# A change to a kernel

A Trainium2 kernel in Tile. Each change is traced through the code before it is run; then its result is given, and at the end why.

## The inputs

From the reference program:

~~~python
D_MODEL = 2048
BATCH = 1
SEQ = 256
DEPTH = 1
D_MIX = D_MODEL
D_SSD = D_MIX // 2
SSD_HEAD_DIM = 64
SSD_HEADS = D_SSD // SSD_HEAD_DIM
SSD_GROUPS = 2
SSD_HEADS_PER_GROUP = SSD_HEADS // SSD_GROUPS
SSD_STATE = 128
SSD_CONV = 5
SSD_CHUNK = 128
SSD_CONV_DIM = D_SSD + 2 * SSD_GROUPS * SSD_STATE
D_POOL = D_MIX - D_SSD
POOL_WINDOWS = (2, 4, 8, 16)
POOL_GROUPS = len(POOL_WINDOWS)
POOL_GROUP_DIM = D_POOL // POOL_GROUPS
D_IN_PROJ = D_SSD + SSD_CONV_DIM + 2 * SSD_HEADS + D_POOL
D_FF = 5632
FFN_CONV = 3
D_PLE = 256
EPS = 1e-6
kernel_name = "hybrid_ssd_pool_convglu_encoder_block"
F32 = jnp.float32
_drawn_inputs = setup_inputs
def setup_inputs(seed: int = 0) -> dict:
    key = jax.random.key(seed)
    ks = jax.random.split(key, 24)
    nrm = lambda k, shape, s: jax.random.normal(k, shape, F32) * s
    gain = lambda k: 1.0 + 0.02 * jax.random.normal(k, (DEPTH, D_MODEL), F32)
    dt0 = jnp.exp(jax.random.uniform(ks[6], (DEPTH, 2, SSD_HEADS), F32,
                                     np.log(1e-3).astype(np.float32), np.log(1e-1).astype(np.float32)))
    dt_bias = dt0 + jnp.log(-jnp.expm1(-dt0))
    return {
        "x": jax.random.normal(ks[0], (BATCH, SEQ, D_MODEL), F32),
        "p": jax.random.normal(ks[1], (DEPTH, BATCH, SEQ, D_PLE), F32),
        "mix_norm_pre": gain(ks[2]),
        "mix_norm_post": gain(ks[3]),
        "w_in": nrm(ks[4], (DEPTH, D_MODEL, D_IN_PROJ), D_MODEL ** -0.5),
        "ssd_conv_w": nrm(ks[5], (DEPTH, SSD_CONV, SSD_CONV_DIM), SSD_CONV ** -0.5),
        "ssd_conv_b": nrm(ks[7], (DEPTH, SSD_CONV_DIM), 0.02),
        "ssd_dt_bias": dt_bias,
        "ssd_a_log": jnp.log(jax.random.uniform(ks[8], (DEPTH, 2, SSD_HEADS), F32, 1.0, 16.0)),
        "ssd_d": 1.0 + 0.1 * jax.random.normal(ks[9], (DEPTH, SSD_HEADS), F32),
        "ssd_norm": 1.0 + 0.02 * jax.random.normal(ks[10], (DEPTH, D_SSD), F32),
        "pool_w": nrm(ks[11], (DEPTH, POOL_GROUPS, POOL_GROUP_DIM, POOL_GROUP_DIM), POOL_GROUP_DIM ** -0.5),
        "pool_scale": 1.0 + 0.1 * jax.random.normal(ks[12], (DEPTH, D_POOL), F32),
        "w_out": nrm(ks[13], (DEPTH, D_MIX, D_MODEL), D_MIX ** -0.5),
        "ffn_norm_pre": gain(ks[14]),
        "ffn_norm_post": gain(ks[15]),
        "w_ffn_up": nrm(ks[16], (DEPTH, D_MODEL, 2 * D_FF), D_MODEL ** -0.5),
        "ffn_conv_w": nrm(ks[17], (DEPTH, FFN_CONV, D_FF), FFN_CONV ** -0.5),
        "ffn_conv_b": nrm(ks[18], (DEPTH, D_FF), 0.02),
        "w_ffn_down": nrm(ks[19], (DEPTH, D_FF, D_MODEL), D_FF ** -0.5),
        "ple_norm_pre": gain(ks[20]),
        "w_ple_gate": nrm(ks[21], (DEPTH, D_MODEL, D_MODEL), D_MODEL ** -0.5),
        "w_ple": nrm(ks[22], (DEPTH, D_PLE, D_MODEL), D_PLE ** -0.5),
        "ple_norm_post": gain(ks[23]),
    }
def setup_inputs(seed=0):
    import zlib
    import numpy as np
    out = dict(_drawn_inputs(seed))
    spreads = {}
    factors = {'mix_norm_pre': 2.885,
     'mix_norm_post': 4.029,
     'ssd_conv_b': 3.502,
     'ssd_norm': 5.457,
     'ffn_norm_pre': 3.78,
     'ffn_norm_post': 18.029,
     'ffn_conv_b': 5.53,
     'ple_norm_pre': 32.761,
     'ple_norm_post': 91.025,
     'ssd_d': 25.444}
    for name, (base, spread) in spreads.items():
        noise = np.random.default_rng([zlib.crc32(name.encode()), seed]).standard_normal(out[name].shape)
        drawn = base * np.exp(spread * noise) if base else spread * noise
        out[name] = __import__('jax').numpy.asarray(drawn.astype(out[name].dtype))
    for name, factor in factors.items():
        out[name] = (out[name] * factor).astype(out[name].dtype)
    return out
~~~

## The kernel

This version passes the check below. Parts that the changes do not touch are left out, as marked.

~~~python
from contextlib import ExitStack, contextmanager, nullcontext
import numpy as np
import concourse.bacc as bacc
import concourse.bass as bass
import concourse.tile as tile
from concourse import mybir
from concourse.bass_utils import run_bass_kernel_spmd
from concourse.masks import make_identity
F32 = mybir.dt.float32
F32R = mybir.dt.float32r
AF = mybir.ActivationFunctionType
ALU = mybir.AluOpType
ORDERED = (mybir.EngineType.Activation, mybir.EngineType.DVE, mybir.EngineType.SP)
P = 128
L = 256
D = 2048
NK = D // P
DSSD = 1024
H = 16
# ... lines 20 to 31 left out
V_MIX, V_SCW, V_SCB, V_SN, V_PS, V_FN = 0, 16, 76, 88, 96, 104
# ... lines 33 to 41 left out
def build(nc, a, out):
# ... lines 43 to 46 left out
    with tile.TileContext(nc) as tc, \
            tc.tile_pool(name="const", bufs=1) as cp, \
            tc.tile_pool(name="weights", bufs=1) as wp, \
            tc.tile_pool(name="pages", bufs=1) as gp, \
            tc.tile_pool(name="small", bufs=1) as sp, \
            tc.tile_pool(name="dram", bufs=1, space=bass.MemoryType.DRAM) as dp, \
            ExitStack() as early, \
            tc.tile_pool(name="pmain", bufs=6, space=bass.MemoryType.PSUM) as pm, \
            tc.tile_pool(name="pmisc", bufs=2, space=bass.MemoryType.PSUM) as pc:
        def ins(r):
            return getattr(r, "ins", r)
        def page(name, dtype=F32):
            return gp.tile([P, 2048], dtype, tag="pg", bufs=13, name=name)
        def mid(name, dtype=F32):
            return gp.tile([P, 1024], dtype, tag="mid", bufs=3, name=name)
        def tiny(name, n=2):
            return sp.tile([P, n], F32, tag="tiny", bufs=40, name=name)
        def main(name):
            return [pm.tile([P, 512], F32, tag="main", name=f"{name}_{i}") for i in range(2)]
        def misc(name):
            return pc.tile([P, 512], F32, tag="misc", name=name)
        def mm(o, lhsT, rhs, start, stop):
            last["pe"] = ins(nc.tensor.matmul(o, lhsT, rhs, start=start, stop=stop, skip_group_check=True))
        ep = early.enter_context(tc.tile_pool(name="early", bufs=1))
        mhalf = cp.tile([P, 4], F32, name="mhalf")
        nc.gpsimd.memset(mhalf, -0.5)
        ident = cp.tile([P, P], F32, name="ident")
        make_identity(nc, ident)
        r0 = wp.tile([P, 2048], F32, tag="raw", bufs=3, name="dtur0")
# ... lines 76 to 79 left out
        acc, acc2 = [main(f"dtu{t}") for t in range(2)], main("dtu2")
# ... lines 81 to 83 left out
        xt = [ep.tile([P, V_SCW + L], F32, name="xt0")] + [page(f"xt{i}") for i in (1, 2)]
# ... lines 85 to 90 left out
        def x_part(k):
            return xt[0][:, V_SCW:] if k == 0 else xt[1 + k // 9][:, (k - 1) % 8 * L:((k - 1) % 8 + 1) * L]
        def xload(k0, k1):
            c = ((k0 - 1) % 8) * L
            last["dma"] = load(xt[1 + k0 // 9][:, c:c + (k1 - k0) * L],
                               a["x_cols"][:, V_SCW + k0 * L:V_SCW + k1 * L])
        last["dma"] = load(xt[0], a["x_cols"][:, :V_SCW + L])
        dtb, alog, dsk = small[:, :32], small[:, 32:64], small[:, 64:80]
        mask = small[:, 80:592].rearrange("p (m f) -> p m f", m=4)
        low, among, four = small[:64, 592:593], small[:64, 593:597], small[:64, 597:601]
        def vec(i):
            return xt[0][:, i:i + 1] if i < V_SCW else vt[:, i - V_SCW:i - V_SCW + 1]
        spare, ready = {}, {}
        def weight_pair(name):
            w = wp.tile([P, 2112], F32R, tag="w", bufs=5, name=f"{name}w")
            return w[:, :1056], w[:, 1056:]
        def split(name, src, nel, cuts=()):
            if name in ready:
                return ready.pop(name)
            if name in spare:
                hi, lo = spare.pop(name)
            else:
                hi, lo = weight_pair(name)
            for c0, c1 in zip((0, *cuts), (*cuts, nel)):
                s = slice(c0, c1)
# ... lines 116 to 119 left out
        def raw(name, src=None):
            r = wp.tile([P, 2048], F32, tag="raw", bufs=3, name=name)
# ... lines 122 to 124 left out
        class Panel:
            def __init__(self, name, nk=NK):
                self.hi = [page(f"{name}h{i}", F32R) for i in range(0, nk, 8)]
                self.lo = [page(f"{name}l{i}", F32R) for i in range(0, nk, 8)]
            def __call__(self, k):
                s = slice((k % 8) * L, (k % 8 + 1) * L)
                return self.hi[k // 8][:, s], self.lo[k // 8][:, s]
        class Pairs:
            def __init__(self, name):
                self.pages = [page(f"{name}{i}", F32R) for i in range(0, NK, 4)]
# ... lines 135 to 139 left out
        def put(dst, src, scale):
            hi, lo = dst
            return (ins(nc.scalar.activation(hi, src, AF.Identity, scale=scale)),
                    ins(nc.vector.scalar_tensor_tensor(lo, src, scale, hi.bitcast(F32),
                                                       op0=ALU.mult, op1=ALU.subtract)))
        LOW_LAST = (0, 2), (1,)
        IN_ORDER = ('dn1',)
        work = []
        chain = {}
        @contextmanager
        def in_order():
            block = nc.cur_bb.bb.instructions
            seen = {i.name for i in block}
            yield
# ... lines 154 to 161 left out
        def aside():
            for job in (work.pop(0) if work else ()):
                job()
        def columns(acc):
            c = 0
            for o in acc:
                yield o, c
                c += o.shape[-1]
        def block_sums(name, w, c0, k, held):
            pg = []
            def fetch():
                r = page(f"{name}b{c0}_{k}")
                pg.append(r)
                load(r, w[c0 // 1024, k // 2])
            def add():
                add_blocks(pg[0])
                if held:
                    sums_[name, c0, k] = pg[0], True
            def store():
                if not held:
                    t = dp.tile([P, 2048], F32, tag=f"{name}s{c0}_{k}", bufs=1, name=f"{name}s{c0}_{k}")
                    nc.gpsimd.dma_start(t, pg[0])
                    sums_[name, c0, k] = t, False
# ... lines 185 to 191 stand in the diff
            yield from block_adds(r)
            t = dp.tile([P, 2048], F32, tag=f"wos{c}_{k}", bufs=1, name=f"wos{c}_{k}")
            nc.gpsimd.dma_start(t, r)
            sums_["wo", c * 1024, k] = t, False
        APART = ("dn",)
        def block_adds(r, t=None):
            v = r.rearrange("p (b c) -> p b c", b=4)
            s = v if t is None else t.rearrange("p (b c) -> p b c", b=4)
            for n, (i, a, b) in enumerate(((1, v, 0), (0, v, 3), (3, s, 1), (2, s, 3))):
                nc.vector.tensor_add(s[:, i], v[:, i], a[:, b])
                if n == 1:
                    yield
        def add_blocks(r, t=None):
            for _ in block_adds(r, t):
                pass
        def seven_products(name, stage, w, k0, c0, a_, acc, alt, start, stop):
            if (stage, c0, k0) in sums_:
# ... lines 209 to 211 left out
                if not held:
                    t = lp.tile([P, 2048], F32, tag="own", bufs=1, name=f"{name}t") if name == "gt18" else page(f"{name}t")
                    last["dma"] = load(t, sums_[stage, c0, k0][0], not name.startswith((*IN_ORDER, "gt18")))
            else:
                r = t = raw(f"{name}r", w[c0 // 1024, k0 // 2])
                if stage in APART:
                    t = page(f"{name}t")
# ... lines 219 to 232 left out
        def combine(name, acc, alt, cut):
            m = [mid(f"{name}v{i}") for i in range(2)]
            p1, s16, s165, s167 = (m[i // 2][:, i % 2 * 512:(i % 2 + 1) * 512] for i in range(4))
            add, sub = nc.vector.tensor_add, nc.vector.tensor_sub
            nc.scalar.copy(p1, alt[0])
            sub(s16, p1, alt[3])
            add(acc[0][0], acc[0][0], p1)
            add(s165, alt[1], s16)
            sub(acc[0][1], acc[0][1], s165)
            add(s167, alt[2], s16)
            add(acc[1][0], acc[1][0], s167)
            add(s165, alt[2], s165)
# ... lines 245 to 250 left out
        def token_major(name, w, c0, ks, get, acc, tail=1, fast=(), alt=None, sums=None, at=()):
            group, held, nu = [], [], len(ks) // 2
            for u in range(nu):
# ... lines 254 to 256 left out
                if u in fast:
                    if u == fast[0]:
                        alt = alt + [misc(f"{name}s{i}") for i in (2, 3)]
                    seven_products(f"{name}{k0}", name[:2], w, k0, c0, sums(k0), acc, alt, u == fast[0], u == fast[-1])
                    continue
                r = None if f"{name}{k0}_0" in ready else raw(f"{name}r{k0}", w[c0 // 1024, k0 // 2])
                for j in range(2):
                    group.append((k0 + j, *split(f"{name}{k0}_{j}", r and r[:, j * 1024:(j + 1) * 1024], 1024)))
# ... lines 265 to 271 left out
                else:
                    order = [(0, o, g, q) for o in columns(acc[0]) for g in group for q in range(3)]
                    held.extend(group)
# ... lines 275 to 299 left out
        def rms(name, parts, scale, n=1):
            base = EPS
            for i, q in enumerate(parts):
                m = tiny(f"{name}m{i}", n)
                nc.gpsimd.tensor_scalar(m, q, scale, base, op0=ALU.mult, op1=ALU.add)
# ... lines 305 to 308 left out
        def panel_part(name, pan, src, vcol, k0, k1):
            first = None
            for k in range(k0, k1, 2):
                ps = misc(f"{name}t{k}")
                for j in range(2):
                    for t in range(2):
                        nc.tensor.transpose(ps[:, (2 * j + t) * P:(2 * j + t + 1) * P],
                                            src[t][:, (k + j) * P:(k + j + 1) * P], ident)
                for j in range(2):
                    done = put(pan(k + j), ps[:, j * L:(j + 1) * L], vec(vcol + k + j))
                    first = first or done
            return first
        def row_rstd(name, src):
            r = []
            for t in range(2):
                q = tiny(f"{name}q{t}", 1)
                junk = page(f"{name}j{t}")
                nc.scalar.activation(junk, src[t], AF.Square, accum_out=q)
                r.append(rms(f"{name}{t}", [q], 1.0 / D))
            return r
        def along_tokens(name, r):
            rb = sp.tile([P, L], F32, tag="rb", bufs=1, name=name)
            ps = misc(f"{name}p")
            for t in range(2):
                w = mid(f"{name}w{t}")
                nc.vector.tensor_copy(w[:, :P], r[t][:, 0:1].to_broadcast([P, P]))
                mm(ps[:, t * P:(t + 1) * P], w[:, :P], ident, True, True)
            nc.vector.tensor_copy(rb, ps[:, :L])
            return rb
        hn = Pairs("hn")
        def x_panel(k0, k1):
            for k in range(k0, k1):
                done = put(hn(k), x_part(k), vec(V_MIX + k))
            return done
# ... lines 343 to 346 left out
        for u in range(0, NK, 2):
            r = [wp.tile([P, 2048], F32, tag="raw", bufs=3, name=f"dtur{u}") if u else r0, page(f"dtur{u + 1}")]
# ... lines 349 to 380 left out
                           [(t, q, (n,)) for qs in LOW_LAST for n in range(3) for q in qs for t in range(2)] if k < 3 else
                           [(t, q) for t in range(2) for q in (0, 2, 1)] if k > NK - 3 else
                           [(t, q) for qs in LOW_LAST for t in range(2) for q in qs]):
                    part(*a_)
        with tc.issue_after(half[0]), tc.issue_after(half[1]):
# ... lines 386 to 391 stand in the diff
            seg_w = seg_w.rearrange("p (a q s) -> p a q s", a=4, q=4)
            seg_x = page("seg_x", F32R)
            nc.scalar.activation(seg_x[64:], xs_[0][64:], AF.Copy, scale=0.0)
            seg_x = seg_x.rearrange("p (a i l) -> p a i l", a=4, i=4)
            for a_ in range(4):
                nc.scalar.activation(seg_w[:32, a_], four[:32].unsqueeze(2).to_broadcast([32, 4, P]), AF.Copy,
                                     scale=-1.0)
                nc.scalar.copy(seg_x[32:64, a_], among[32:].unsqueeze(2).to_broadcast([32, 4, P]))
            aneg = ep.tile([P, 32], F32, name="aneg")
            nc.scalar.activation(aneg, alog, AF.Exp)
            nc.gpsimd.tensor_scalar(aneg, aneg, -1.0, None, op0=ALU.mult)
            pt = page("pt")[:, :512].rearrange("p (k t) -> p k t", k=2)
# ... lines 404 to 408 left out
        pmat = page("pmat")
        load(pmat, a["pool_matrix"])
        poolw = page("poolw")
        load(poolw, a["pool_w_"])
        dt = ep.tile([P, 2, 32], F32, name="dt")
        ut = page("u")
        for t in range(2):
            nc.vector.scalar_tensor_tensor(dt[:, t, :], acc[t][0][:, :32], rx[t], dtb, op0=ALU.mult, op1=ALU.add)
            nc.scalar.activation(ut[:, t * 1024:t * 1024 + 320], acc[t][0][:, 32:352], AF.Identity, scale=rx[t])
            nc.vector.tensor_scalar(ut[:, t * 1024 + 320:t * 1024 + 672], acc[t][1][:, :352], rx[t], None,
# ... lines 419 to 424 stand in the diff
        nc.vector.tensor_tensor(e1, e1, dtf, op=ALU.min)
        nc.scalar.activation(e1, e1, AF.Exp)
        nc.vector.tensor_scalar(e2, e1, 2.0, None, op0=ALU.add)
        nc.vector.reciprocal(e2, e2)
        nc.vector.tensor_mul(e1, e1, e2)
        nc.vector.tensor_mul(e2, e1, e1)
        nc.vector.tensor_scalar(e3, e2, 1.0 / 15.0, None, op0=ALU.mult)
        for c in (13, 11, 9, 7, 5, 3):
            nc.vector.scalar_tensor_tensor(e3, e3, 1.0 / c, e2, op0=ALU.add, op1=ALU.mult)
        nc.vector.scalar_tensor_tensor(e3, e3, 1.0, e1, op0=ALU.add, op1=ALU.mult)
        nc.vector.tensor_scalar(e3, e3, 2.0, None, op0=ALU.mult)
        nc.vector.scalar_tensor_tensor(dtf, dtf, 0.0, e3, op0=ALU.max, op1=ALU.add)
        da = ep.tile([P, 2, 32], F32, name="da")
        da4 = ep.tile([P, 2, 2, 4, H], F32, name="da4")
        nc.vector.tensor_tensor(da, dt, aneg.unsqueeze(1).to_broadcast([P, 2, 32]), op=ALU.mult)
        for d in range(2):
# ... lines 441 to 455 stand in the diff
                   mask[:, 3 * (a_ % 2), :], True, True)
            yield
            hi, c = page("seg_h", F32R)[:64, :512], page("seg_c")[:64, :512]
# ... lines 459 to 464 stand in the diff
                nc.scalar.activation(seg_x[:32, :, i, :], c4[:32], AF.Copy, scale=among[:32, i:i + 1])
# ... lines 466 to 474 stand in the diff
            for d in range(2):
                mm(ps[d], seg_w[:, 2 * t + d, q], seg_x[:, 2 * t + d].rearrange("p i l -> p (i l)"), True, True)
            yield
            e = ee[t][:, q * 512:(q + 1) * 512]
# ... lines 479 to 486 stand in the diff
        def pool_mix(g):
# ... lines 488 to 493 stand in the diff
                    mm(ps[:, c * L + t0:c * L + t1],
                       ut[:, s * 1024 + g * 256 + c * P:s * 1024 + g * 256 + (c + 1) * P],
                       pmat[:, (2 * g + s) * L + t0:(2 * g + s) * L + t1], s == 0, s == 1)
            yield
            c = slice(g * 512, (g + 1) * 512)
# ... lines 499 to 513 stand in the diff
                    wh, wl = (v[:, c * 256 + d * P:c * 256 + (d + 1) * P] for v in pw[g])
# ... lines 515 to 520 stand in the diff
                nc.scalar.activation(hi, o, AF.Identity, scale=v)
# ... lines 522 to 536 stand in the diff
                og = ps[:, s * L + (1 - s) * P:s * L + (2 - s) * P]
                for d in range(2):
# ... lines 539 to 556 stand in the diff
            w0 = V_SCW + 4 * slab + 2 * i
            for f in range(2):
                nc.scalar.copy(sc[:, f * L:(f + 1) * L], acc[f][:, L:])
            yield
# ... lines 561 to 566 stand in the diff
            for f in range(2):
                s = slice(f * L, (f + 1) * L)
                nc.scalar.activation(out[:, s], sc[:, s], AF.Identity, bias=vec(V_SCB + 4 * slab + 2 * i + f),
                                     scale=vec(w0 + 24 + f))
            yield
            for f in range(2):
                o, x_ = (v[:, f * L:(f + 1) * L] for v in (out, sc))
                for j in (0, 1, 3, 4):
                    d = j - 2
                    lo, hi = max(0, -d), L - max(0, d)
                    nc.vector.scalar_tensor_tensor(o[:, lo:hi], x_[:, lo + d:hi + d], vec(w0 + 12 * j + f),
                                                   o[:, lo:hi], op0=ALU.mult, op1=ALU.add)
                yield
# ... lines 580 to 612 stand in the diff
            pd = misc(f"yd{t}{g}")
            for h in range(8):
# ... lines 615 to 638 stand in the diff
            for g in list(going):
# ... lines 640 to 647 stand in the diff
        pieces += [(f"z{2 * u}", w_z[0, u], j) for u in range(NK // 2) for j in range(2)]
        fetched = {}
        def next_piece():
            if not pieces:
                return
            name, src, j = pieces.pop(0)
            if j == 0:
                fetched["raw"] = raw(f"{name}r", src)
            ready[f"{name}_{j}"] = split(f"{name}_{j}", fetched["raw"][:, j * 1024:(j + 1) * 1024], 1024)
# ... lines 657 to 661 left out
            start(n)
        zacc = []
        with in_order():
            for _ in range(5):
                next_piece()
# ... lines 667 to 687 stand in the diff
                go_on()
        assert not (work or pieces or begin or ready)
        zt = page("zt")
        rz = [tiny(f"rz{t}", 3) for t in range(2)]
        for t in range(2):
            nc.gpsimd.tensor_scalar(rz[t][:, 0:1], rx[t], 0.5, None, op0=ALU.mult)
            nc.gpsimd.tensor_mul(rz[t][:, 1:2], rz[t][:, 0:1], rz[t][:, 0:1])
            nc.gpsimd.tensor_scalar(rz[t][:, 1:2], rz[t][:, 1:2], 2.0 / DSSD, None, op0=ALU.mult)
# ... lines 696 to 698 left out
            for g in range(2):
                yg = ys[:, g * 512:(g + 1) * 512]
                zg = zs[:, g * 512:(g + 1) * 512]
                nc.scalar.activation(zg, zacc[t][g], AF.Tanh, scale=rz[t][:, 0:1])
                nc.vector.scalar_tensor_tensor(zg, zg, 1.0, zacc[t][g], op0=ALU.add, op1=ALU.mult)
# ... lines 704 to 706 left out
            nc.gpsimd.tensor_scalar(r, r, rz[t][:, 0:1], None, op0=ALU.mult)
            for g in range(2):
                yg = ys[:, g * 512:(g + 1) * 512]
                nc.vector.tensor_scalar(yg, yg, r[:, g:g + 1], None, op0=ALU.mult)
        cat.hi[0], cat.lo[0] = page("cath0", F32R), page("catl0", F32R)
        def job(f, *args):
            return lambda: f(*args)
        def y_turn(k):
            ps = misc(f"yt{k}")
            for j in range(2):
                for t in range(2):
                    nc.tensor.transpose(ps[:, (2 * j + t) * P:(2 * j + t + 1) * P],
# ... lines 719 to 725 stand in the diff
            return g
        def pair_sums(name, s, o, a11, a21, a12, a22):
            s1, s2, s3, s4 = (s[:, i * P:(i + 1) * P] for i in range(4))
            nc.vector.tensor_sub(s1, a22, a21)
            nc.vector.tensor_sub(s3, a11, a21)
# ... lines 731 to 737 left out
        class Sums:
            def __init__(self, name, pan):
                self.name, self.pan, self.pages, self.got = name, pan, [], {}
            def __call__(self, k):
                if k not in self.got:
                    n = len(self.got)
                    if n % 2 == 0:
                        self.pages.append(page(f"{self.name}p{k}", F32R))
                    s = mid(f"{self.name}s{k}")
                    c = slice((k % 8) * L, (k % 8 + 2) * L)
# ... lines 748 to 754 left out
        def sublayer(name, w, ks, get, gain, h, vnext, panel=Panel, fast=((), ()), sums=None, at=(), row=None, then=()):
            mg = []
            sq = [[], []]
            for half in range(2):
                alt = main(f"{name}s{half}") if fast[half] and half == 0 else []
                acc = [main(f"{name}a{half}{t}") for t in range(2)]
                if fast[half]:
                    alt += main(f"{name}s{half}") if half else []
                token_major(f"{name}{half}", w, half * 1024, ks[half], get, acc, 1, fast[half], alt, sums, at if half else ())
                mg.append(page(f"{name}m{half}"))
                for t in range(2):
                    for n in range(2):
                        q = tiny(f"{name}q{t}{half}{n}", 1)
                        m = mg[half][:, t * 1024 + n * 512:t * 1024 + (n + 1) * 512]
                        junk = sp.tile([P, 512], F32, tag="junk", bufs=1, name=f"{name}j{t}{half}{n}")
                        c = slice(half * 1024 + n * 512, half * 1024 + (n + 1) * 512)
                        b = acc[t][n]
                        if row:
                            nc.scalar.activation(junk, b, AF.Square, scale=row[t], accum_out=q)
                            nc.vector.scalar_tensor_tensor(m, b, row[t], gain[:, c], op0=ALU.mult, op1=ALU.mult)
# ... lines 775 to 777 left out
                        sq[t].append(q)
            r = [rms(f"{name}{t}", sq[t], 1.0 / D) for t in range(2)]
            pan = panel(f"{name}x")
            for c in range(4):
                s = slice(c * 512, (c + 1) * 512)
                for t in range(2):
                    m = mg[c // 2][:, t * 1024 + c % 2 * 512:t * 1024 + (c % 2 + 1) * 512]
                    nc.vector.scalar_tensor_tensor(h[t][:, s], m, r[t], h[t][:, s],
                                                   op0=ALU.mult, op1=ALU.add)
# ... lines 787 to 790 left out
        def ple(half):
            pl = page(f"pl{half}")
            acc = [main(f"ple{half}{t}") for t in range(2)]
            token_major(f"ple{half}", w_ple, half * 1024, [0, 1], lambda k: (pth[:, k, :], ptl[:, k, :]), acc)
            for t in range(2):
                for n in range(2):
                    nc.scalar.activation(pl[:, t * 1024 + n * 512:t * 1024 + (n + 1) * 512], acc[t][n],
                                         AF.Copy, scale=0.5)
            return pl
        early.close()
        lp = early.enter_context(tc.tile_pool(name="late", bufs=1))
        h = [page(f"h{t}") for t in range(2)]
        for t in range(2):
            load(h[t], x[t * P:(t + 1) * P, :])
        hf = sublayer("wo", w_out, (list(range(8, 16)) + list(range(8)), [8,9,10,11,12,13,0,1,2,3,14,15,4,5,6,7]), cat, gload("gmix", a["mix_norm_post"][0]), h,
# ... lines 806 to 808 left out
        def norms_row():
            rb = sp.tile([P, L], F32, tag="rb", bufs=1, name="rfb")
            ps = misc("rfbp")
            w = sp.tile([P, 512], F32, tag="junk", bufs=1, name="rfbw")
            def spread():
                for t in range(2):
                    nc.vector.tensor_copy(w[:, t * P:(t + 1) * P], rf[t][:, 0:1].to_broadcast([P, P]))
# ... lines 816 to 819 left out
            def take():
                nc.vector.tensor_copy(rb, ps[:, :L])
                slab["rfb"] = rb
            return spread, turn, take
        h_kept = []
        for t in range(2):
            h_kept.append(dp.tile([P, D], F32, tag=f"h{t}", bufs=1, name=f"h_kept{t}"))
# ... lines 827 to 837 left out
        for i, w_ in enumerate(which[2:] + which[:2]):
            fetch, add, store = block_sums(*w_, i >= len(which) - 2)
# ... lines 840 to 857 left out
        def own_place(k):
            n = OWN.index(k)
            if n < 3:
                if n == 2:
                    return lp.tile([P, 1024], F32R, name=f"hd{k}")
                if n == 0:
                    own_pages.append(lp.tile([P, 2048], F32R, tag="own", bufs=1, name="hd"))
# ... lines 865 to 870 left out
        def hid_sums_jobs(k):
            o = []
            def make():
                o.append(lp.tile([P, 1024], F32R, tag="hs", bufs=2, name=f"he{k}"))
# ... lines 875 to 886 left out
        parts, slab = [], {}
# ... lines 888 to 1147 left out
~~~

## The check

Each version is built for the chip and then run in the instruction-level simulator with its race detector on. The run must end, and the outputs must be finite and agree with the reference within bounds. A version can fail by a data race, a semaphore race, a deadlock, NaN or inf, wrong values, a read of memory that it has not written, or a refusal by the build. The simulator fills memory that was never written with NaN and refuses most reads of bytes that still belong to an earlier tile. Tile gives a tile its slot at its first write; tiles of one tag take their slots in the order in which the code first writes them, while other ready work may be reordered; a deadlock over slots is found when the kernel is built.

## Change 1, to the kernel above

~~~diff
--- before.py
+++ after.py
@@ -185,7 +185,7 @@
             return fetch, add, store
         early_raw = {}
         def early_fetch(c, k):
-            early_raw[c, k] = page(f"wob{c}_{k}") if c else ep.tile([P, 2048], F32, tag="wob", bufs=1, name=f"wob{c}_{k}")
+            early_raw[c, k] = page(f"wob{c}_{k}") if (c, k) == (0, 2) else ep.tile([P, 2048], F32, tag="wob", bufs=1, name=f"wob{c}_{k}")
             load(early_raw[c, k], w_out[c, k // 2])
         def early_add(c, k):
             r = early_raw.pop((c, k))
@@ -386,6 +386,7 @@
             xs_ = [page(f"x{t}") for t in range(2)]
             for t in range(2):
                 load(xs_[t], x[t * P:(t + 1) * P, :])
+            early_fetch(0, 0)
             rx = row_rstd("rx", xs_)
             seg_w = page("seg_w", F32R)
             nc.scalar.activation(seg_w[64:], xs_[0][64:], AF.Copy, scale=0.0)
@@ -419,6 +420,10 @@
                                     op0=ALU.mult)
             nc.scalar.activation(ut[:, t * 1024 + 672:(t + 1) * 1024], acc2[t][:, :352], AF.Identity, scale=rx[t])
         rxb = along_tokens("rxb", rx)
+        early_fetch(0, 2)
+        list(early_add(0, 0))
+        list(early_add(0, 2))
+        early_fetch(1, 0)
         dtf = dt.rearrange("p t h -> p (t h)")
         e1, e2, e3 = (ep.tile([P, 64], F32, name=f"sp{i}") for i in range(3))
         nc.vector.tensor_scalar(e1, dtf, -1.0, None, op0=ALU.mult)
@@ -441,15 +446,28 @@
             nc.vector.tensor_scalar(da4[:, :, d], da[:, :, d * H:(d + 1) * H].unsqueeze(2).to_broadcast([P, 2, 4, H]),
                                     1.0 - 2.0 * d, None, op0=ALU.mult)
         dec = ep.tile([P, 4, H], F32, name="dec")
+        room, done = {"misc": 2, "mid": 3, "main": 3, "wob": 1}, set()
+        def take(kind, n=1):
+            while room[kind] < n:
+                yield
+            room[kind] -= n
+        def give(kind, n=1):
+            room[kind] += n
+        def after(*names):
+            while not done.issuperset(names):
+                yield
         def decays():
+            yield from take("misc")
             dps = misc("dps")
             for i, (m, t, d) in enumerate(((2, 0, 0), (3, 1, 1), (0, 1, 0), (1, 0, 1))):
                 mm(dps[:, i * H:(i + 1) * H], mask[:, m, :], da[:, t, d * H:(d + 1) * H], True, True)
             yield
             nc.scalar.activation(dec.rearrange("p a h -> p (a h)"), dps[:, :64], AF.Exp)
+            give("misc")
             for d in range(2):
                 nc.gpsimd.tensor_mul(dec[:, d, :], dec[:, d, :], dt[:, d, d * H:(d + 1) * H])
         def seg_sums():
+            yield from take("misc")
             cps = misc("cps")
             for a_ in range(4):
                 mm(cps[:64, a_ * P:(a_ + 1) * P], da4[:, a_ // 2, a_ % 2].rearrange("p r h -> p (r h)"),
@@ -459,6 +477,7 @@
             nc.scalar.copy(hi, cps[:64, :])
             yield
             nc.vector.scalar_tensor_tensor(c, hi.bitcast(F32), low, cps[:64, :], op0=ALU.mult, op1=ALU.add)
+            give("misc")
             yield
             c4 = c.rearrange("p (a l) -> p a l", a=4)
             for i in range(4):
@@ -466,9 +485,12 @@
             yield
             for i in range(4):
                 nc.scalar.activation(seg_w[32:64, :, i, :], c4[32:], AF.Copy, scale=four[32:, i:i + 1])
+            done.add("sums")
         ee = {}
         def seg(i):
             t, q = divmod(i, 4)
+            yield from after("sums")
+            yield from take("main")
             if q == 0:
                 ee[t] = page(f"E{t}")
             ps = main(f"seg{i}")
@@ -479,8 +501,10 @@
             nc.scalar.copy(e, ps[0])
             yield
             nc.vector.tensor_tensor(e, ps[1], e, op=ALU.min)
+            give("main")
             yield
             nc.scalar.activation(e, e, AF.Exp)
+            done.add(f"seg{i}")
         cat = Panel.__new__(Panel)
         cat.hi, cat.lo = [None, None], [None, None]
         mixes, pw = [], {}
@@ -488,6 +512,7 @@
             if g == 0:
                 mixes.extend((page("mixh", F32R), page("mixl", F32R)))
             mixh, mixl = mixes
+            yield from take("misc")
             ps = misc(f"mx{g}")
             for c in range(2):
                 for s, (t0, t1) in enumerate(((0, P + 8), (P - 8, L))):
@@ -499,15 +524,20 @@
             nc.scalar.copy(mixh[:, c], ps)
             yield
             nc.vector.tensor_sub(mixl[:, c], ps, mixh[:, c].bitcast(F32))
+            give("misc")
+            done.add(f"mix{g}")
         def pool_map(g):
             if g == 0:
                 cat.hi[1], cat.lo[1] = page("cath1", F32R), page("catl1", F32R)
+            yield from take("mid")
             o, w = mid(f"pwp{g}", F32R), poolw[:, g * 512:(g + 1) * 512]
             pw[g] = o[:, :512], o[:, 512:]
             nc.scalar.copy(pw[g][0], w)
             yield
             nc.vector.tensor_sub(pw[g][1], w, pw[g][0].bitcast(F32))
             yield
+            yield from after(f"mix{g}")
+            yield from take("misc")
             ps = misc(f"pw{g}")
             for d in range(2):
                 for c in range(2):
@@ -515,6 +545,7 @@
                     xh, xl = (v[:, (2 * g + c) * L:(2 * g + c + 1) * L] for v in mixes)
                     for q, (ww, xx) in enumerate(((wh, xh), (wh, xl), (wl, xh))):
                         mm(ps[:, d * L:(d + 1) * L], ww, xx, d == 0 and c == 0 and q == 0, c == 1 and q == 2)
+            give("mid")
             yield
             parts = [(cat(8 + 2 * g + d), ps[:, d * L:(d + 1) * L], vec(V_PS + 2 * g + d)) for d in range(2)]
             for (hi, lo), o, v in parts:
@@ -522,15 +553,20 @@
             yield
             for (hi, lo), o, v in parts:
                 nc.vector.scalar_tensor_tensor(lo, o, v, hi.bitcast(F32), op0=ALU.mult, op1=ALU.subtract)
+            give("misc")
         cbm = page("cbm")[:, :1536].rearrange("p (m g s l) -> p m g s l", m=3, g=2, s=2)
         xs = page("xs")
         conved = {}
         def cb(g):
+            yield from after("cv2")
             cv = conved[2]
+            yield from take("misc")
             ps = misc(f"cb{g}")
             for s in range(2):
                 mm(ps[:, s * L:(s + 1) * L], cv[:, g * L + s * P:g * L + (s + 1) * P],
                    cv[:, (2 + g) * L:(3 + g) * L], True, True)
+            if g == 1:
+                give("mid")
             yield
             for s in range(2):
                 dg = ps[:, s * L + s * P:s * L + (s + 1) * P]
@@ -539,18 +575,25 @@
                     nc.vector.scalar_tensor_tensor(cbm[:, d, g, s, :], dg, 0.25, mask[:, d, :],
                                                    op0=ALU.mult, op1=ALU.mult)
                 nc.scalar.activation(cbm[:, 2, g, s, :], og, AF.Copy, scale=0.25)
+            give("misc")
+            done.add(f"cb{g}")
         def xs_turn(slab):
-            cv, pss = conved[slab], []
+            yield from after(f"cv{slab}")
+            yield from take("main")
+            cv, pss = conved[slab], main(f"xt{slab}")
             for t in range(2):
-                ps = misc(f"xt{slab}{t}")
-                pss.append(ps)
                 for f in range(4):
-                    nc.tensor.transpose(ps[:, f * P:(f + 1) * P], cv[:, f * L + t * P:f * L + (t + 1) * P], ident)
+                    nc.tensor.transpose(pss[t][:, f * P:(f + 1) * P], cv[:, f * L + t * P:f * L + (t + 1) * P], ident)
+            give("mid")
             yield
             for t, ps in enumerate(pss):
                 nc.scalar.activation(xs[:, t * 1024 + slab * 512:t * 1024 + (slab + 1) * 512], ps, AF.Copy, scale=0.5)
+            give("main")
+            done.add(f"xs{slab}")
         def half_slab_out(slab, i, acc):
             if i == 0:
+                assert room["mid"]
+                room["mid"] -= 1
                 conved[slab] = mid(f"cv{slab}")
             sc = ep.tile([P, 512], F32, tag="xr", bufs=2, name=f"xr{slab}{i}")
             out = conved[slab][:, i * 512:(i + 1) * 512]
@@ -561,6 +604,7 @@
             for f in range(2):
                 s = slice(f * L, (f + 1) * L)
                 nc.vector.tensor_add(sc[:, s], sc[:, s], acc[f][:, :L])
+            give("main")
             v = sc.rearrange("p (f t) -> p f t", f=2)
             nc.vector.tensor_tensor(v, v, rxb.unsqueeze(1).to_broadcast([P, 2, L]), op=ALU.mult)
             yield
@@ -580,33 +624,46 @@
             nc.scalar.activation(sc, out, AF.Tanh, scale=0.5)
             yield
             nc.vector.scalar_tensor_tensor(out, sc, 1.0, out, op0=ALU.add, op1=ALU.mult)
+            if i:
+                done.add(f"cv{slab}")
         def weigh(t, g):
-            w = mid(f"w{t}{g}")
-            for h in range(8):
-                nc.scalar.activation(w[:, h * P:(h + 1) * P], cbm[:, 1, g, t, :], AF.Identity,
-                                     scale=dt[:, t, H + 8 * g + h:H + 8 * g + h + 1])
-            yield
-            for h in range(8):
-                nc.vector.scalar_tensor_tensor(w[:, h * P:(h + 1) * P], cbm[:, 0, g, t, :],
-                                               dt[:, t, 8 * g + h:8 * g + h + 1], w[:, h * P:(h + 1) * P],
-                                               op0=ALU.mult, op1=ALU.add)
-                if h == 3:
-                    yield
+            yield from after(f"cb{g}", *(f"seg{4 * t + 2 * g + i}" for i in range(2)))
+            yield from take("wob")
+            w = ep.tile([P, 2048], F32, tag="wob", bufs=1, name=f"w{t}{g}").rearrange("p (d c) -> p d c", d=2)
+            for d in range(2):
+                for h in range(8):
+                    nc.scalar.activation(w[:, d, h * P:(h + 1) * P], cbm[:, d, g, t, :], AF.Copy,
+                                         scale=dt[:, t, d * H + 8 * g + h:d * H + 8 * g + h + 1])
+                    if h == 3:
+                        yield
+                yield
+            nc.vector.tensor_add(w[:, 0], w[:, 0], w[:, 1])
             yield
             es = ee[t][:, g * 1024:(g + 1) * 1024]
-            nc.vector.tensor_mul(es, es, w)
+            nc.vector.tensor_mul(es, es, w[:, 0])
+            give("wob")
+            done.add(f"w{t}{g}")
         def by_head(ap_, n=H):
             return ap_.rearrange("p (h c) -> p h c", h=n)
-        def far(t):
-            xd[t] = page(f"xd{t}")[:, :1024]
-            nc.vector.tensor_tensor(by_head(xd[t]), by_head(xs[:, t * 1024:(t + 1) * 1024]),
-                                    dec[:, t, :].unsqueeze(2).to_broadcast([P, H, 64]), op=ALU.mult)
-        def skip(t):
-            nc.vector.tensor_tensor(by_head(y[:, t * 1024:(t + 1) * 1024]), by_head(xs[:, t * 1024:(t + 1) * 1024]),
-                                    dsk.unsqueeze(2).to_broadcast([P, H, 64]), op=ALU.mult)
+        def far(t, g):
+            yield from after(f"xs{g}", "seg7")
+            c = slice(g * 512, (g + 1) * 512)
+            if not xd:
+                xd.extend(page("xd").rearrange("p (t c) -> p t c", t=2)[:, t_] for t_ in range(2))
+            nc.vector.tensor_tensor(by_head(xd[t][:, c], 8), by_head(xs[:, t * 1024 + g * 512:t * 1024 + (g + 1) * 512], 8),
+                                    dec[:, t, 8 * g:8 * g + 8].unsqueeze(2).to_broadcast([P, 8, 64]), op=ALU.mult)
+            done.add(f"far{t}{g}")
+        def skip(t, g):
+            yield from after(f"xs{g}")
+            c = slice(t * 1024 + g * 512, t * 1024 + (g + 1) * 512)
+            nc.vector.tensor_tensor(by_head(y[:, c], 8), by_head(xs[:, c], 8),
+                                    dsk[:, 8 * g:8 * g + 8].unsqueeze(2).to_broadcast([P, 8, 64]), op=ALU.mult)
+            done.add(f"skip{t}{g}")
         def mix(t, g):
             c0 = t * 1024 + g * 512
             s = 1 - t
+            yield from after(f"far{s}{g}", f"skip{t}{g}", f"w{t}{g}")
+            yield from take("misc", 2)
             po = misc(f"yo{t}{g}")
             with tc.issue_after(last["pe"]):
                 mm(po, cbm[:, 2, g, s, :], xd[s][:, g * 512:(g + 1) * 512], True, True)
@@ -615,24 +672,25 @@
                 mm(pd[:, h * 64:(h + 1) * 64], ee[t][:, (8 * g + h) * P:(8 * g + h + 1) * P],
                    xs[:, c0 + h * 64:c0 + (h + 1) * 64], True, True)
             yield
+            yield from take("mid")
             tm = mid(f"ym{t}{g}")[:, :512]
             nc.vector.tensor_tensor(by_head(tm, 8), by_head(po, 8),
                                     dec[:, 2 + s, 8 * g:8 * g + 8].unsqueeze(2).to_broadcast([P, 8, 64]), op=ALU.mult)
             nc.vector.tensor_add(y[:, c0:c0 + 512], y[:, c0:c0 + 512], pd)
             nc.vector.tensor_add(y[:, c0:c0 + 512], y[:, c0:c0 + 512], tm)
-        xd = {}
+            give("misc", 2)
+            give("mid")
+        xd = []
         y = page("y")
         begin = {
-            1: [lambda: pool_mix(0)], 2: [lambda: pool_mix(1)], 4: [lambda: pool_mix(2)], 5: [lambda: pool_mix(3)],
-            6: [seg_sums], 7: [decays], 9: [lambda: early_fetch(0, 0)],
-            11: [lambda: seg(0)], 12: [lambda: seg(1), lambda: cb(0)], 13: [lambda: seg(2), lambda: cb(1)],
-            14: [lambda: weigh(0, 0)], 15: [lambda: seg(3)], 16: [lambda: seg(4)], 17: [lambda: seg(5)],
-            18: [lambda: pool_map(0)], 19: [lambda: seg(6)], 20: [lambda: seg(7), lambda: early_add(0, 0)],
-            21: [lambda: pool_map(1)], 22: [lambda: xs_turn(0)], 23: [lambda: pool_map(2)],
-            24: [lambda: weigh(0, 1), lambda: pool_map(3), lambda: early_fetch(0, 2)],
-            26: [lambda: xs_turn(1), lambda: weigh(1, 0)], 27: [lambda: weigh(1, 1), lambda: far(1), lambda: far(0)],
-            28: [lambda: skip(0), lambda: skip(1), lambda: mix(0, 0)], 29: [lambda: mix(0, 1), lambda: early_add(0, 2)],
-            30: [lambda: mix(1, 0)], 31: [lambda: mix(1, 1), lambda: early_fetch(1, 0)],
+            1: [(pool_mix, 0)], 2: [(pool_mix, 1)], 3: [(early_add, 1, 0)], 4: [(pool_mix, 2)], 5: [(pool_mix, 3)],
+            6: [(seg_sums,), (pool_map, 0)], 7: [(decays,), (pool_map, 1)], 8: [(pool_map, 2)],
+            11: [(seg, 0)], 12: [(seg, 1), (cb, 0), (pool_map, 3)], 13: [(cb, 1), (seg, 2)], 15: [(seg, 3), (weigh, 0, 0)],
+            16: [(seg, 4)], 17: [(seg, 5)], 18: [(seg, 6), (weigh, 0, 1)], 19: [(seg, 7)],
+            20: [(xs_turn, 0)], 21: [(weigh, 1, 0)], 22: [(far, 0, 0), (far, 1, 0)],
+            23: [(skip, 0, 0), (skip, 1, 0)], 24: [(weigh, 1, 1), (mix, 0, 0)],
+            25: [(mix, 1, 0)], 26: [(xs_turn, 1)], 27: [(far, 0, 1), (far, 1, 1), (skip, 0, 1), (skip, 1, 1)],
+            28: [(mix, 0, 1)], 29: [(mix, 1, 1)],
         }
         going = []
         def go_on():
@@ -640,8 +698,8 @@
                 if next(g, g) is g:
                     going.remove(g)
         def start(n):
-            for f in begin.pop(n, ()):
-                g = f()
+            for f, *v in begin.pop(n, ()):
+                g = f(*v)
                 if hasattr(g, "__next__") and next(g, g) is not g:
                     going.append(g)
         pieces = [(f"xb{s}{i}{u}", w_xbc[2 * s + i, u], j) for s in (2, 0, 1) for i in range(2) for u in range(2) for j in range(2)]
@@ -667,21 +725,25 @@
             for n in range(24):
                 slab, i, q = (2, 0, 1)[n // 8], n // 4 % 2, n % 4
                 if q == 0:
+                    assert room["main"]
+                    room["main"] -= 1
                     acc = main(f"xbc{slab}{i}")
                 feature_pairs(q, ready.pop(f"xb{slab}{i}{q // 2}_{q % 2}"), hn, acc)
                 if q == 3:
-                    done = half_slab_out(slab, i, acc)
-                    next(done)
+                    ends = half_slab_out(slab, i, acc)
+                    next(ends)
                     go_on()
-                    next(done)
+                    next(ends)
                     next_piece()
-                    next(done)
-                    going.append(done)
+                    next(ends)
+                    going.append(ends)
                 else:
                     go_on()
                     next_piece()
                 start(n)
             work.extend([lambda n=n: z_step(n)] for n in range(24, 32))
+            assert room["main"] >= 2
+            room["main"] -= 2
             zacc.extend(main(f"z{t}") for t in range(2))
             token_major("z", w_z, 0, list(range(NK)), hn, zacc)
             while going:
@@ -719,7 +781,7 @@
                                         y[:, t * 1024 + (k + j) * P:t * 1024 + (k + j + 1) * P], ident)
             for j in range(2):
                 put(cat(k + j), ps[:, j * L:(j + 1) * L], vec(V_SN + k + j))
-        work.extend([[lambda: list(early_add(1, 0))], [job(y_turn, 0)], [job(y_turn, 2), job(y_turn, 4)], [job(y_turn, 6)]])
+        work.extend([[], [job(y_turn, 0)], [job(y_turn, 2), job(y_turn, 4)], [job(y_turn, 6)]])
         def gload(name, src):
             g = cp.tile([P, D], F32, tag="gain", name=name)
             load(g, src.partition_broadcast(P))
~~~

### Trace

1. Hunks in order.
- `early_fetch`: only (0,2) becomes a page; the others use `ep` tag "wob", bufs=1.
- Fetch (0,0) moves before `row_rstd`. After `rxb` come fetch (0,2), both adds with their DRAM stores, then fetch (1,0).
- New Python counters: `room` = misc 2, mid 3, main 3 pairs, wob 1. New `done` set with `take`, `give`, `after`.
- `decays`, `seg_sums`, `seg`, `pool_mix`, `pool_map`, `cb` gain counters.
- `xs_turn` moves from misc to a main pair.
- `half_slab_out` charges mid and returns main.
- `weigh` writes [P,2,1024] in the wob slot instead of a mid.
- `far` and `skip` are split by g; `xd` becomes a list.
- `mix` waits on names, misc×2 and mid.
- `begin` is retimed; `start` unpacks tuples; `done` becomes `ends` in the loop; z asserts two main pairs.
- `early_add(1,0)` leaves the later `work` list, and an empty job stands in its place.

2. Early blocks. "wob" is first written by wob0_0, then wob1_0, then w00, w01, w10, w11. Does any of them need a slot held by something written later? `list(early_add(0, 0))` emits the four adds and the gpsimd store before `early_fetch(1, 0)`. `(early_add, 1, 0)` starts at n=3 and ends at n=4, while `weigh` starts at n=15. Each wait points back in program order. Tile tracks the DMA read of the old tile, so the activation into w00 waits for that store. `room["wob"]`=1 ignores wob1_0, but the real release precedes w00 in the text. The sums keys ("wo",0,0), ("wo",0,2), ("wo",1024,0) are unchanged. The creation of `sums_` is in left-out lines, so its place is not judged.

3. Can the counters hang or trip an assert? Each n up to 23 does `go_on` and then `start`.
- n=1: mix0, misc 1. n=2: mix1, misc 0. n=3: cv2 takes mid→2; mix0 ends, misc 1. n=4: mix1 ends, misc 2; mix2 starts, 1. n=5: mix3, misc 0.
- n=6: mix2 ends, misc 1; seg_sums takes it, 0; pool_map0, mid 1. n=7: mix3 ends, misc 1; decays, 0; pool_map1, mid 0.
- n=8: seg_sums gives, pool_map0 takes misc, emits matmuls, mid 1; decays gives, misc 1; pool_map2, mid 0.
- n=9: pool_map1 matmuls, misc 0, mid 1. n=10: "sums" done; pool_map0 ends; pool_map2 matmuls, mid 2.
- n=11: `assert room["mid"]` sees 2→1 for cv0. "cv2" done (half appended at n=7, four steps). Main is back to 3; seg0 takes one, 2.

4. Middle trips, main pairs.
- n=12: acc→1, seg1→0; cb0 misc 1; pool_map3 mid 0.
- n=13: seg0 gives, seg2 takes, main 0; cb0 writes cbm; cb1 emits and gives cv2's mid, 1. cb0's reads of cv2 were emitted at n=12, so that give is not early.
- n=14: seg1 gives, 1; pool_map3 matmuls, mid 2.
- n=15: seg2 and the half slab give, 3; seg3→2; weigh00 starts, since seg1's exp was emitted in this `go_on`.
- n=16: the assert sees 2→1; seg4→0. n=17: seg3 gives, seg5 takes, 0. n=18: likewise seg6, 0.
- n=19: cv1 takes mid 2→1; seg5 and the half slab give, main 2; seg7→1; "cv0" done.
- n=20: the assert sees 1→0, the tightest point. seg6 then gives, and xs_turn(0) takes it.
- n=21: seg7 and xs_turn give, 2. n=23: the half slab gives, 3.
- z: `assert room["main"] >= 2` sees 3→1. xs_turn(1) can still take the last pair: 4+2=6 real banks. No assert fires.

5. End of the loop. weigh00 ends at n=20, weigh01 runs 20..24, weigh10 24..27, weigh11 27..29. `while going: go_on()` drains the rest, assuming the hidden `z_step` calls `go_on` twice a trip. "cv1" comes four steps after n=23. mix(t,g) needs far(1-t,g), skip(t,g) and w(t,g), and every one has a start entry. `take("misc", 2)` takes both or nothing, and no holder waits for misc. mix then takes mid with at least one free, and nobody holding mid waits on mix. So there is no circular wait in Python, and `begin` is emptied, since its last key is 29.

6. Pages, 13 slots, counted by first write and last reader.
- After `u`: hn 4, seg_w, seg_x, pmat, poolw, u = 9; wob0_2 briefly makes 10.
- mixes make 11. pmat and u have their last reader at n=5. seg_h and seg_c then give 11, seg_h ends at n=8, and cath1 at n=9 gives 11 again.
- n=10: seg_c ends, catl1 is written, 11. n=12: E0, 12. n=13: cbm, 13.
- E1 is first written at n=17. Would it be a fourteenth? pool_map3's matmuls, the last readers of mixh/mixl, were emitted at n=14, and poolw's last read at n=13. E1 is therefore 11.
- xs at n=21: seg_w and seg_x had their last matmul at n=19, so 10.

7. Is `xd` one page? In `xd.extend(page("xd").rearrange(...)[:, t_] for t_ in range(2))` the element expression is evaluated per trip, so two tiles are created. xd[0] is half 0 of the first and xd[1] is half 1 of the second. Both are written by `far` before `mix` reads them under the same list entries, so values hold. The count is hn 4, cath1/catl1, E0/E1, cbm, xs, two xd, y = 13: it fits exactly. `after(..., "seg7")` puts seg_w and seg_x behind. The next pages, such as zt, come after hn's last reader. Two tiles share the name "xd"; the Trainium skill does not say whether that matters, and the printed code sets no rule against it.

8. Are counter gives ever ahead of the last reader? seg gives after the min that reads ps[1]; ps[0] was read earlier. half_slab_out gives after the adds that read acc. xs_turn gives cv after its transposes and main after both activations. mix gives misc after both `po` and `pd` are read. Tile guards the real slots anyway.

9. Values. `weigh` multiplies `cbm[:, d, g, t, :]` by `dt[:, t, d*H + 8g+h]`: d=0 and d=1 match the old pair, and the add gives the same sum. All 2048 columns are written before `tensor_add`. The in-place add of equal, aligned ranges is element by element. `AF.Copy` with a [P,1] scale already stands in seg_sums. far/skip slices for g=1 use columns 512..1023 and heads 8..15, covering both halves of xd and y. xs[…g*512] comes from slab g, guarded by `xs{g}`. dec is emitted at n=8, gpsimd multiply included.

10. New operands. Transposes into main write F32 in 512-column banks, one bank each, [P,128] pieces; ScalarE may read PSUM. The wob operations are all in SBUF, and no gpsimd operation touches PSUM. SBUF does not grow. The `done` rename matters: the loop no longer rebinds the set that half_slab_out's `done.add` uses. norms_row's `take` is local to it.

11. Weighing. The riskiest new accesses are E1's and the second xd's first writes against 13 pages. They are closed by pool_map3's matmuls at n=14 and by `yield from after(f"xs{g}", "seg7")`. The remaining doubt is the exact fit of 13 and the hidden z_step. The forecast is that the version builds, ends and agrees.

Verdict before the run: it passes the check (chance of passing: 80 in 100).

### Result

The version passed the check.

## Why change 1 passed

A near version deadlocked:

~~~text
DeadlockException: Deadlock detected!
Tile w01_1270 (needed by I-1271, InstActivation from kernel.py::593) is waiting for a slot of tag 'wob' of pool 'early' (bufs=1); all of that tag's slots are held by w00_1163.
Tile xt01_1405 (needed by I-1406, InstMatmult from kernel.py::553) is waiting for a slot of tag 'misc' of pool 'pmisc' (bufs=2); all of that tag's slots are held by pw0_1338, xt00_1400.
Tile z6r_1566 (needed by I-1567, InstDMACopy from kernel.py::90) is waiting for a slot of tag 'raw' of pool 'weights' (bufs=3); all of that tag's slots are held by z0r_1307, z2r_1395, z4r_1482.
[cut]
~~~

From that version to this one (the hunks that bear on the fault; 13 others are left out):

~~~diff
--- before.py
+++ after.py
@@ -447,5 +447,16 @@
                                     1.0 - 2.0 * d, None, op0=ALU.mult)
         dec = ep.tile([P, 4, H], F32, name="dec")
+        room, done = {"misc": 2, "mid": 3, "main": 3, "wob": 1}, set()
+        def take(kind, n=1):
+            while room[kind] < n:
+                yield
+            room[kind] -= n
+        def give(kind, n=1):
+            room[kind] += n
+        def after(*names):
+            while not done.issuperset(names):
+                yield
         def decays():
+            yield from take("misc")
             dps = misc("dps")
             for i, (m, t, d) in enumerate(((2, 0, 0), (3, 1, 1), (0, 1, 0), (1, 0, 1))):
@@ -545,16 +576,23 @@
                                                    op0=ALU.mult, op1=ALU.mult)
                 nc.scalar.activation(cbm[:, 2, g, s, :], og, AF.Copy, scale=0.25)
+            give("misc")
+            done.add(f"cb{g}")
         def xs_turn(slab):
-            cv, pss = conved[slab], []
+            yield from after(f"cv{slab}")
+            yield from take("main")
+            cv, pss = conved[slab], main(f"xt{slab}")
             for t in range(2):
-                ps = misc(f"xt{slab}{t}")
-                pss.append(ps)
                 for f in range(4):
-                    nc.tensor.transpose(ps[:, f * P:(f + 1) * P], cv[:, f * L + t * P:f * L + (t + 1) * P], ident)
+                    nc.tensor.transpose(pss[t][:, f * P:(f + 1) * P], cv[:, f * L + t * P:f * L + (t + 1) * P], ident)
+            give("mid")
             yield
             for t, ps in enumerate(pss):
                 nc.scalar.activation(xs[:, t * 1024 + slab * 512:t * 1024 + (slab + 1) * 512], ps, AF.Copy, scale=0.5)
+            give("main")
+            done.add(f"xs{slab}")
         def half_slab_out(slab, i, acc):
             if i == 0:
+                assert room["mid"]
+                room["mid"] -= 1
                 conved[slab] = mid(f"cv{slab}")
             sc = ep.tile([P, 512], F32, tag="xr", bufs=2, name=f"xr{slab}{i}")
@@ -586,33 +625,44 @@
             yield
             nc.vector.scalar_tensor_tensor(out, sc, 1.0, out, op0=ALU.add, op1=ALU.mult)
+            if i:
+                done.add(f"cv{slab}")
         def weigh(t, g):
+            yield from after(f"cb{g}", *(f"seg{4 * t + 2 * g + i}" for i in range(2)))
+            yield from take("wob")
             w = ep.tile([P, 2048], F32, tag="wob", bufs=1, name=f"w{t}{g}").rearrange("p (d c) -> p d c", d=2)
-            w = [w[:, d] for d in range(2)]
             for d in range(2):
                 for h in range(8):
-                    nc.scalar.activation(w[d][:, h * P:(h + 1) * P], cbm[:, d, g, t, :], AF.Copy,
+                    nc.scalar.activation(w[:, d, h * P:(h + 1) * P], cbm[:, d, g, t, :], AF.Copy,
                                          scale=dt[:, t, d * H + 8 * g + h:d * H + 8 * g + h + 1])
                     if h == 3:
                         yield
                 yield
-            nc.vector.tensor_add(w[0], w[0], w[1])
+            nc.vector.tensor_add(w[:, 0], w[:, 0], w[:, 1])
             yield
             es = ee[t][:, g * 1024:(g + 1) * 1024]
-            nc.vector.tensor_mul(es, es, w[0])
+            nc.vector.tensor_mul(es, es, w[:, 0])
+            give("wob")
+            done.add(f"w{t}{g}")
         def by_head(ap_, n=H):
             return ap_.rearrange("p (h c) -> p h c", h=n)
         def far(t, g):
+            yield from after(f"xs{g}", "seg7")
             c = slice(g * 512, (g + 1) * 512)
-            if g == 0:
-                xd[t] = page(f"xd{t}")[:, :1024]
+            if not xd:
+                xd.extend(page("xd").rearrange("p (t c) -> p t c", t=2)[:, t_] for t_ in range(2))
             nc.vector.tensor_tensor(by_head(xd[t][:, c], 8), by_head(xs[:, t * 1024 + g * 512:t * 1024 + (g + 1) * 512], 8),
                                     dec[:, t, 8 * g:8 * g + 8].unsqueeze(2).to_broadcast([P, 8, 64]), op=ALU.mult)
+            done.add(f"far{t}{g}")
         def skip(t, g):
+            yield from after(f"xs{g}")
             c = slice(t * 1024 + g * 512, t * 1024 + (g + 1) * 512)
             nc.vector.tensor_tensor(by_head(y[:, c], 8), by_head(xs[:, c], 8),
                                     dsk[:, 8 * g:8 * g + 8].unsqueeze(2).to_broadcast([P, 8, 64]), op=ALU.mult)
+            done.add(f"skip{t}{g}")
         def mix(t, g):
             c0 = t * 1024 + g * 512
             s = 1 - t
+            yield from after(f"far{s}{g}", f"skip{t}{g}", f"w{t}{g}")
+            yield from take("misc", 2)
             po = misc(f"yo{t}{g}")
             with tc.issue_after(last["pe"]):
@@ -628,14 +679,16 @@
             nc.vector.tensor_add(y[:, c0:c0 + 512], y[:, c0:c0 + 512], pd)
             nc.vector.tensor_add(y[:, c0:c0 + 512], y[:, c0:c0 + 512], tm)
-        xd = {}
+            give("misc", 2)
+            give("mid")
+        xd = []
         y = page("y")
         begin = {
             1: [(pool_mix, 0)], 2: [(pool_mix, 1)], 3: [(early_add, 1, 0)], 4: [(pool_mix, 2)], 5: [(pool_mix, 3)],
-            6: [(seg_sums,)], 7: [(decays,)],
-            11: [(seg, 0)], 12: [(seg, 1), (cb, 0)], 13: [(seg, 2), (cb, 1)], 15: [(seg, 3), (weigh, 0, 0)],
-            16: [(seg, 4)], 17: [(seg, 5)], 18: [(pool_map, 0), (weigh, 0, 1)], 19: [(seg, 6)],
-            20: [(seg, 7)], 21: [(xs_turn, 0), (weigh, 1, 0)], 22: [(pool_map, 1), (far, 0, 0), (far, 1, 0)],
-            23: [(pool_map, 2), (skip, 0, 0), (skip, 1, 0)], 24: [(weigh, 1, 1), (mix, 0, 0)],
-            25: [(mix, 1, 0), (pool_map, 3)], 26: [(xs_turn, 1)], 27: [(far, 0, 1), (far, 1, 1), (skip, 0, 1), (skip, 1, 1)],
+            6: [(seg_sums,), (pool_map, 0)], 7: [(decays,), (pool_map, 1)], 8: [(pool_map, 2)],
+            11: [(seg, 0)], 12: [(seg, 1), (cb, 0), (pool_map, 3)], 13: [(cb, 1), (seg, 2)], 15: [(seg, 3), (weigh, 0, 0)],
+            16: [(seg, 4)], 17: [(seg, 5)], 18: [(seg, 6), (weigh, 0, 1)], 19: [(seg, 7)],
+            20: [(xs_turn, 0)], 21: [(weigh, 1, 0)], 22: [(far, 0, 0), (far, 1, 0)],
+            23: [(skip, 0, 0), (skip, 1, 0)], 24: [(weigh, 1, 1), (mix, 0, 0)],
+            25: [(mix, 1, 0)], 26: [(xs_turn, 1)], 27: [(far, 0, 1), (far, 1, 1), (skip, 0, 1), (skip, 1, 1)],
             28: [(mix, 0, 1)], 29: [(mix, 1, 1)],
         }
~~~

The riskiest place is the single "wob" slot. `weigh(0, 1)` still starts at n=18, while `weigh(0, 0)`, started at n=15, emits `nc.vector.tensor_mul(es, es, w[:, 0])` only at n=20. Now `yield from take("wob")` holds w01 back until `give("wob")`, which follows that multiply, so w01's first write stands after w00's last reader in program order.

The near version had no such line. Its w01 activation was emitted at n=18, ahead of w00's add (n=19) and multiply (n=20). The message says w01 waits for a 'wob' slot held by w00. The likely cycle: ScalarE waits there; its later `nc.scalar.copy(sc[:, f * L:(f + 1) * L], acc[f][:, L:])` at n=19 feeds VectorE adds emitted before w00's multiply; so the slot is never released.

The second entry matches `xs_turn`. At n=21 it wanted two misc tiles while pw0, filled at n=20, had its last reader at n=22. Now it takes `main(f"xt{slab}")` behind `take("main")`, and the pool maps start earlier. The z6r wait is likely a consequence. The rule, from the check and the message: a tile gets its slot at first write, so with in-order engines the safe order is to emit the old tile's last use first.

On a chip. No chip run of this version is shown, and a pass in the simulator leaves that open.

The trace in hindsight. Steps 3 to 5 decided it. Recounted, the trips, assert values, weigh spans 20..24, 24..27, 27..29 and the 13 pages hold.

Step 5 is false in "no holder waits for misc": `pool_map` does `yield from take("mid")` and, still holding it, `yield from take("misc")`. What protects it is timing: pool_map3 gets misc at n=14 and ends at n=16, before any mix starts at n=24.

Step 5 named the spans but not the old hazard that w01 would be written before w00's last reader.

The pass settles the doubts over 13 pages, two tiles named "xd", and the build-time slot order. Step 2 rested on hidden `sums_`, step 5 on hidden `z_step`; the run supports the first, and of `z_step` only that the jobs drain.

To carry over. When generator jobs interleave on in-order engines and share a tag with few slots, tabulate for each tile the trip of its first write and of its predecessor's last reader. A gate ahead of the next first write, which returns the slot only after that reader is emitted, keeps the safe order; so does emitting that reader first without a gate.
